# A change to a kernel

A Trainium2 kernel in Tile for eight cores. Each change is traced through the code before it is run; then its result is given, and at the end why.

## The inputs

From the reference program:

~~~python
D_MODEL = 1024
BATCH = 1
SEQ = 512
DEPTH = 1
MEM_LEN = 256
EPS = 1e-6
SSD_HEADS = 16
SSD_HEAD_DIM = 64
SSD_WIDTH = SSD_HEADS * SSD_HEAD_DIM
SSD_GROUPS = 4
SSD_STATE = 128
CONV_WIDTH = 4
SSD_CHUNK = 128
CONV_CH = SSD_WIDTH + 2 * SSD_GROUPS * SSD_STATE
DA_HEADS = 8
DA_HEAD_DIM = 64
DA_V_DIM = 2 * DA_HEAD_DIM
DA_WIDTH = DA_HEADS * DA_V_DIM
Q_BLOCK = 128
NUM_BUCKETS = 32
MAX_DISTANCE = 128
IN_SIZES = (SSD_WIDTH, CONV_CH, SSD_HEADS, DA_WIDTH, DA_WIDTH, DA_WIDTH)
IN_WIDTH = SSD_WIDTH + CONV_CH + SSD_HEADS + 3 * DA_WIDTH
MIX_WIDTH = SSD_WIDTH + DA_WIDTH
CROSS_HEADS = 4
CROSS_HEAD_DIM = D_MODEL // CROSS_HEADS
D_FF = 2816
kernel_name = 'hymba_ssd_diffattn_macaron_layer'
~~~

The reference program's inputs, by name, type and shape, before any split over the cores:

~~~text
x: bfloat16 [1, 512, 1024]
mem: bfloat16 [1, 256, 1024]
norm_ffn1_w: bfloat16 [1, 1024]
ffn1_w_in: bfloat16 [1, 1024, 5632]
ffn1_w_out: bfloat16 [1, 2816, 1024]
norm_mix_w: bfloat16 [1, 1024]
w_in_mix: bfloat16 [1, 1024, 6160]
conv_w: bfloat16 [1, 4, 2048]
conv_b: bfloat16 [1, 2048]
dt_bias: bfloat16 [1, 16]
a_log: bfloat16 [1, 16]
d_skip: bfloat16 [1, 16]
ssd_norm_w: bfloat16 [1, 1024]
lambda_q1: bfloat16 [1, 64]
lambda_k1: bfloat16 [1, 64]
lambda_q2: bfloat16 [1, 64]
lambda_k2: bfloat16 [1, 64]
subln_w: bfloat16 [1, 128]
rel_bias: bfloat16 [32, 8]
w_out_mix: bfloat16 [1, 2048, 1024]
norm_cross_w: bfloat16 [1, 1024]
norm_mem_w: bfloat16 [1, 1024]
w_cq: bfloat16 [1, 1024, 1024]
w_ck: bfloat16 [1, 1024, 1024]
w_cv: bfloat16 [1, 1024, 1024]
w_co: bfloat16 [1, 1024, 1024]
norm_ffn2_w: bfloat16 [1, 1024]
ffn2_w_in: bfloat16 [1, 1024, 5632]
ffn2_w_out: bfloat16 [1, 2816, 1024]
norm_final_w: bfloat16 [1024]
~~~

## The kernel

This version passes the check below.

~~~python
import math
import numpy as np
import concourse.bass as bass
from concourse import mybir
BF = mybir.dt.bfloat16
HF = mybir.dt.float16
F32 = mybir.dt.float32
I32 = mybir.dt.int32
AF = mybir.ActivationFunctionType
AL = mybir.AluOpType
AX = mybir.AxisListType
EPS = 1e-6
LAMBDA_INIT = 0.8 - 0.6 * math.exp(-0.0)
ALL8 = ("core_a", "core_b", "hbm")
NEG = -1.0e30
def input_shard_spec():
    return {
        "ffn1_w_out": (None, ALL8, None),
        "ffn2_w_out": (None, ALL8, None),
        "w_cq": (None, None, ("core_a", "core_b")),
        "w_ck": (None, None, ("core_a", "core_b")),
        "w_cv": (None, None, ALL8),
        "w_co": (None, ALL8, None),
        "rel_bias": (None, ALL8),
        "dt_bias": (None, ALL8),
        "a_log": (None, ALL8),
        "d_skip": (None, ALL8),
        "ssd_norm_w": (None, ALL8),
    }
def _const_table():
    t = np.zeros((128, 4 * 128 + 512 + 8 * 8), dtype=np.float32)
    r = np.arange(128)
    t[:, 0:128] = np.eye(128)
    t[:, 128:256] = np.eye(128)[::-1]
    t[:, 256:384] = (r[:, None] <= r[None, :])
    t[:, 384:512] = np.where(r[:, None] > r[None, :], NEG, 0.0)
    n = 511 - np.arange(512)
    nf = np.maximum(n, 1).astype(np.float32)
    large = 16 + (np.log(nf / np.float32(16)) / np.float32(math.log(8.0)) * np.float32(16)).astype(np.int32)
    bucket = np.where(n < 16, n, np.minimum(large, 31))
    t[bucket, 512 + np.arange(512)] = 1.0
    return t
def _pair_table():
    c = np.arange(8)
    return (c[:, None] // 2 == c[None, :] // 2).astype(np.float32)
def kernel(tc, ins, outs):
    import ml_dtypes
    nc = tc.nc
    out = outs[0]
    V, S, G, T = nc.vector, nc.scalar, nc.gpsimd, nc.tensor
    GROUPS = [list(range(8))]
    ctab = nc.inline_tensor(_const_table().astype(ml_dtypes.bfloat16), name="ctab")
    ptab = nc.inline_tensor(_pair_table(), name="ptab")
    brow_d = nc.dram_tensor("bias_row", [640], BF)
    with (
        tc.sbuf_pool(name="cst", bufs=1) as cp,
        tc.sbuf_pool(name="tmp", bufs=2) as tp,
        tc.psum_pool(name="ps", bufs=8) as pp,
    ):
        def ps():
            return pp.tile([128, 512], F32, name="ps", tag="ps")
        def psb():
            return pp.tile([128, 1024], HF, name="psb", tag="ps")
        def keep(shape, dt, name):
            return cp.tile(shape, dt, name=name)
        def tmp(shape, dt, name, bufs=None):
            return tp.tile(shape, dt, name=name, tag=name, **({} if bufs is None else {"bufs": bufs}))
        D = nc.sync.dma_start
        x_in = ins["x"][0]
        xh = [cp.tile([128, 2, 1024], BF, name=f"x{h}", tag="rows", bufs=2) for h in range(2)]
        ct = keep([128, 1088], BF, "ct")
        nc.scalar.dma_start(out=ct[:, 0:1024], in_=ctab[:, 0:1024])
        D(out=xh[0][:], in_=x_in[0:256, :].rearrange("(c p) d -> p c d", p=128))
        pid = nc.sync.partition_id()
        def nvec(name):
            t = keep([128, 8], BF, "v_" + name)
            nc.scalar.dma_start(out=t[:], in_=(ins[name][0] if len(ins[name].shape) == 2 else ins[name][:]).rearrange("(p k) -> p k", p=128))
            return t
        nw = {n: nvec(n) for n in ("norm_ffn1_w", "norm_mix_w", "norm_cross_w", "norm_mem_w", "norm_ffn2_w", "norm_final_w")}
        def kp(ap):
            return ap.rearrange("(p k) c -> p k c", p=128)
        def load_win(name):
            g = cp.tile([128, 8, 352], BF, name=name + "_g", tag="win_g")
            u = cp.tile([128, 8, 352], BF, name=name + "_u", tag="win_u")
            src = kp(ins[name][0])
            for k0 in (0, 4):
                D(out=g[:, k0:k0 + 4, :], in_=src[:, k0:k0 + 4, bass.ds(pid * 352, 352)])
                D(out=u[:, k0:k0 + 4, :], in_=src[:, k0:k0 + 4, bass.ds(pid * 352 + 2816, 352)])
            return g, u
        def load_wout(name):
            w = cp.tile([128, 3, 1024], BF, name=name, tag="wout")
            src = ins[name][0]
            D(out=w[:, 0:2, :], in_=src[0:256, :].rearrange("(j p) c -> p j c", p=128))
            D(out=w[0:96, 2, :], in_=src[256:352, :])
            return w
        w1 = load_win("ffn1_w_in")
        D(out=xh[1][:], in_=x_in[256:512, :].rearrange("(c p) d -> p c d", p=128))
        w1o = load_wout("ffn1_w_out")
        xr = keep([32, 2, 1024], BF, "xr")
        for h in range(2):
            for j in range(2):
                D(out=xr[16 * j:16 * j + 16, h, :], in_=x_in[bass.ds(pid * 16 + (256 * h + 128 * j), 16), :])
        wm = kp(ins["w_in_mix"][0])
        pair = pid // 2
        wT = keep([128, 8, 5, 128], BF, "wT")
        for i, off in ((1, 1024 + 1024 + pair * 128), (2, 1024 + 1536 + pair * 128), (0, 1024 + pid * 128)):
            D(out=wT[:, :, i, :], in_=wm[:, :, bass.ds(off, 128)])
        wZ = keep([128, 8, 258], BF, "wZ")
        D(out=wZ[:, :, 256:258], in_=wm[:, :, bass.ds(3072 + pid * 2, 2)])
        D(out=wZ[:, :, 0:128], in_=wm[:, :, bass.ds(pid * 128, 128)])
        D(out=wZ[:, :, 128:256], in_=wm[:, :, bass.ds(3088 + 2048 + pid * 128, 128)])
        for i, off in ((3, 3088 + pid * 128), (4, 3088 + 1024 + pid * 128)):
            D(out=wT[:, :, i, :], in_=wm[:, :, bass.ds(off, 128)])
        wmo = keep([128, 2, 1024], BF, "wmo")
        for i in range(2):
            D(out=wmo[:, i, :], in_=ins["w_out_mix"][0][bass.ds(pid * 128 + 1024 * i, 128), :])
        mem = cp.tile([128, 2, 1024], BF, name="mem", tag="rows", bufs=2)
        D(out=mem[:], in_=ins["mem"][0].rearrange("(c p) d -> p c d", p=128))
        wcq = keep([128, 8, 256], BF, "wcq")
        wck = keep([128, 8, 256], BF, "wck")
        wcv = keep([128, 8, 128], BF, "wcv")
        wco = keep([128, 1024], BF, "wco")
        D(out=wck[:], in_=kp(ins["w_ck"][0]))
        D(out=wcv[:], in_=kp(ins["w_cv"][0]))
        D(out=wcq[:], in_=kp(ins["w_cq"][0]))
        D(out=wco[:], in_=ins["w_co"][0])
        w2 = load_win("ffn2_w_in")
        w2o = load_wout("ffn2_w_out")
        pa = nc.scalar.partition_id()
        pra = pa // 2
        DS = nc.scalar.dma_start
        crow = keep([12, 128], BF, "crow")
        brow = keep([1, 3, 128], BF, "brow")
        for i, off in enumerate((pa * 128, 1024 + pra * 128, 1536 + pra * 128)):
            DS(out=crow[4 * i:4 * i + 4, :], in_=ins["conv_w"][0][:, bass.ds(off, 128)])
            DS(out=brow[:, i, :], in_=ins["conv_b"][0:1, bass.ds(off, 128)])
        dtb = keep([128, 2], BF, "dtb")
        alog = keep([128, 2], BF, "alog")
        dsk = keep([128, 2], BF, "dsk")
        for t, n in ((dtb, "dt_bias"), (alog, "a_log"), (dsk, "d_skip")):
            DS(out=t[:], in_=ins[n][0:1, :].broadcast_to([128, 2]))
        snw = keep([128, 1], BF, "snw")
        DS(out=snw[:], in_=ins["ssd_norm_w"][0].rearrange("(p o) -> p o", o=1))
        slw = keep([128, 1], BF, "slw")
        DS(out=slw[:], in_=ins["subln_w"][0].rearrange("(p o) -> p o", o=1))
        rb = keep([32, 1], BF, "rb")
        DS(out=rb[:], in_=ins["rel_bias"][:, :])
        lq = keep([128, 4, 64], BF, "lq")
        for i, n in enumerate(("lambda_q1", "lambda_k1", "lambda_q2", "lambda_k2")):
            DS(out=lq[:, i, :], in_=ins[n][0:1, :].broadcast_to([128, 64]))
        pm = keep([128, 8], F32, "pm")
        DS(out=pm[:], in_=ptab[bass.ds(pa, 1), :].broadcast_to([128, 8]))
        ident = ct[:, 0:128]
        antid = ct[:, 128:256]
        mneg = ct[:, 384:512]
        onehot = ct[0:32, 512:1024]
        rx = [[keep([128, 8, 256], HF, f"rx{i}{h}") for h in range(2)] for i in range(2)] * 2
        ev = [[keep([128, 8, 256], HF, f"ev{i}{h}") for h in range(2)] for i in range(2)]
        ev.append(ev[0])
        rss = [keep([128, 8, 2], F32, f"rss{h}") for h in range(2)]
        fin = [[keep([128, 1024], BF, f"fin{h}{j}") for j in range(2)] for h in range(2)]
        shared = [t[:] for r in rx[:2] + ev[:2] + fin for t in r] + [t[:] for t in rss]
        with tc.collective(replica_groups=GROUPS, shared_outs=shared, sems=20) as cc:
            sem = iter(cc.sems)
            def a2a(dst, src):
                s = next(sem)
                d = dst[:] if src.dtype == HF else dst[:].bitcast(BF)
                inc = cc.remote_dma_broadcast_einops(d, src, remote_sem=s, rearrange="R p S f -> S p R f")
                cc.wait_inc(s, inc, acquire=[d])
            def allg(dst, src, pattern="R p f -> S p R f"):
                s = next(sem)
                inc = cc.remote_dma_broadcast_einops(dst[:], src, remote_sem=s, repeat=pattern)
                cc.wait_inc(s, inc, acquire=[dst[:]])
            onesm = keep([128, 128], BF, "onesm")
            V.memset(onesm[:], 1.0 / 1024.0)
            ones_f = keep([128, 128], F32, "ones_f")
            V.memset(ones_f[:], 1.0)
            ones_r = keep([1, 256], BF, "ones_r")
            V.memset(ones_r[:], 1.0)
            idh = keep([128, 128], HF, "idh")
            V.tensor_copy(idh[:], ident)
            triu = keep([128, 128], F32, "triu")
            V.tensor_copy(triu[:], ct[:, 256:384])
            def rsqrt(v, n, tag, p=128):
                it = tmp([128, n], I32, "rsi" + tag)
                y = tmp([128, n], F32, "rsy" + tag)
                a = tmp([128, n], F32, "rsa" + tag)
                V.tensor_scalar(it[:p], v.bitcast(I32), 1, None, op0=AL.logical_shift_right)
                V.tensor_scalar(y[:p].bitcast(I32), it[:p], -1.0, float(0x5F3759DF), op0=AL.mult, op1=AL.add)
                for _ in range(2):
                    V.tensor_tensor(out=a[:p], in0=y[:p], in1=y[:p], op=AL.mult)
                    V.scalar_tensor_tensor(out=a[:p], in0=a[:p], scalar=-0.5, in1=v, op0=AL.mult, op1=AL.mult)
                    V.scalar_tensor_tensor(out=y[:p], in0=a[:p], scalar=1.5, in1=y[:p], op0=AL.add, op1=AL.mult)
                return y[:p]
            def evac(i, dst, src):
                if i % 2 == 0:
                    S.copy(dst, src)
                else:
                    V.tensor_copy(dst, src)
            def norm_rows(xt, wv, dst, tag):
                ss = tmp([128, 2], F32, "ss" + tag)
                for c in range(2):
                    junk = tmp([128, 1024], BF, "sqj", bufs=1)
                    S.activation(junk[:], xt[:, c, :], AF.Square, accum_out=ss[:, c:c + 1])
                v = tmp([128, 2], F32, "vv" + tag)
                V.tensor_scalar(v[:], ss[:], 1.0 / 1024.0, EPS, op0=AL.mult, op1=AL.add)
                r = rsqrt(v[:], 2, "2")
                xs = tmp([128, 2, 1024], HF, "xs", bufs=1)
                for c in range(2):
                    V.tensor_scalar(xs[:, c, :], xt[:, c, :], r[:, c:c + 1], None, op0=AL.mult)
                xv = xs[:].rearrange("p c (q m) -> p c m q", m=8)
                for m0 in (0, 4):
                    pt = psb()
                    pv = pt[:].rearrange("p (m t) -> p m t", m=4)
                    for m in range(4):
                        for c in range(2):
                            T.transpose(pv[:, m, c * 128:(c + 1) * 128], xv[:, c, m0 + m, :], idh[:])
                    V.tensor_tensor(out=dst[:, m0:m0 + 4, :], in0=pv,
                                    in1=wv[:, m0:m0 + 4].unsqueeze(2).broadcast_to([128, 4, 256]), op=AL.mult)
            def sec(ap):
                return ap.rearrange("p (q m) -> p m q", m=8)
            def out_proj(lhs_list, part):
                pv = part[:].rearrange("q s (m j p) -> q m j s p", m=8, j=2)
                for m in range(8):
                    po = ps()
                    for i, (w, r) in enumerate(lhs_list):
                        T.matmul(po[:, 0:256], sec(w)[:, m, :], r, start=i == 0, stop=i == len(lhs_list) - 1)
                    evac(m, pv[:, m], po[:, 0:256].rearrange("q (j s p) -> q j s p", j=2, s=8))
            def part_tile(dt=HF):
                return tmp([128, 8, 256], dt, "part", bufs=3)
            HID = ((0, 128), (128, 128), (256, 96))
            def ffn(win, wo, rhs, kouter, dt):
                g, u = win
                pgs = {}
                def mm(which, w, j, k):
                    o, n = HID[j]
                    if (which, j) not in pgs:
                        pgs[which, j] = ps()
                    T.matmul(pgs[which, j][:n, 0:256], w[:, k, o:o + n], rhs(k), start=k == 0, stop=k == 7)
                if kouter:
                    for k0 in (0, 4):
                        for which, w in (("g", g), ("u", u)):
                            for j in range(3):
                                for k in range(k0, k0 + 4):
                                    mm(which, w, j, k)
                hs = []
                for j, (o, n) in enumerate(HID):
                    if not kouter:
                        for k in range(8):
                            mm("g", g, j, k)
                        for k in range(8):
                            mm("u", u, j, k)
                    pg, pu = pgs["g", j], pgs["u", j]
                    th = tmp([128, 256], F32, "th")
                    S.activation(th[:n], pg[:n, 0:256], AF.Tanh, scale=0.5)
                    t = tmp([128, 256], F32, "gt")
                    V.scalar_tensor_tensor(out=t[:n], in0=th[:n], scalar=1.0, in1=pg[:n, 0:256], op0=AL.add, op1=AL.mult)
                    h = tmp([128, 256], dt, f"h{j}")
                    V.tensor_tensor(out=h[:n], in0=t[:n], in1=pu[:n, 0:256], op=AL.mult)
                    hs.append((wo[:n, j, :], h[:n]))
                part = part_tile(dt)
                out_proj(hs, part)
                return part
            xown = {}
            def bound(i, h, scale, wv, dst):
                p = ps()
                rv = rx[i][h][:] if i < 3 else rx[i][h][:].bitcast(BF)
                for r in range(8):
                    T.matmul(p[:, 0:256], ident, rv[:, r, :], start=r == 0, stop=r == 7)
                xn = tmp([128, 256], F32, f"xo{h}")
                V.scalar_tensor_tensor(out=xn[:], in0=p[:, 0:256], scalar=scale, in1=xown[h], op0=AL.mult, op1=AL.add)
                xown[h] = xn[:]
                sq = tmp([128, 256], BF, "sq")
                S.activation(sq[:], xn[:], AF.Square)
                u = tmp([128, 256], F32, "xu")
                G.tensor_tensor(out=u[:].rearrange("p (m t) -> p m t", m=8), in0=xn[:].rearrange("p (m t) -> p m t", m=8),
                                in1=wv[:].unsqueeze(2).broadcast_to([128, 8, 32]), op=AL.mult)
                pn = ps()
                for m in range(8):
                    T.matmul(pn[:, 0:32], onesm[:], sq[:, m * 32:(m + 1) * 32], start=m == 0, stop=m == 7)
                v = tmp([128, 32], F32, "bv")
                V.tensor_scalar(v[:], pn[:, 0:32], EPS, None, op0=AL.add)
                r = rsqrt(v[:], 32, "b")
                xb = tmp([128, 256], HF, "xb")
                V.tensor_tensor(out=xb[:].rearrange("p (m t) -> p m t", m=8), in0=u[:].rearrange("p (m t) -> p m t", m=8),
                                in1=r.unsqueeze(1).broadcast_to([128, 8, 32]), op=AL.mult)
                if dst is not None:
                    allg(dst, xb[:])
                else:
                    pt = psb()
                    for m in range(8):
                        T.transpose(pt[0:32, m * 128:(m + 1) * 128], xb[:, m * 32:(m + 1) * 32], idh[:])
                    fo = tmp([32, 1024], BF, "fo")
                    fv = fo[:].rearrange("t (q m) -> t m q", m=8)
                    pv = pt[0:32, :].rearrange("t (m q) -> t m q", m=8)
                    S.copy(fv[:, 0:4, :], pv[:, 0:4, :])
                    V.tensor_copy(fv[:, 4:8, :], pv[:, 4:8, :])
                    for j in range(2):
                        allg(fin[h][j], fo[16 * j:16 * j + 16, :], "R p f -> S (R p) f")
                        t0 = 256 * h + 128 * j
                        nc.sync.dma_start(out=out[0, t0:t0 + 128, :], in_=fin[h][j][:])
            def chunk_rhs(t):
                v = t[:].rearrange("q r (m j p) -> q m j r p", m=8, j=2)
                return lambda k: v[:, k]
            pcw = pp.tile([128, 1024], BF, name="pcw", tag="ps")
            T.transpose(pcw[:, 0:12], crow[:], ident[0:12, 0:12])
            cw = keep([128, 12], F32, "cw")
            V.tensor_scalar(cw[:], pcw[:, 0:12], 0.5, None, op0=AL.mult)
            diag = keep([128, 12, 128], BF, "diag")
            for i in range(12):
                G.tensor_scalar(diag[:, i, :], ident, cw[:, i:i + 1], None, op0=AL.mult)
            hb = keep([1, 3, 128], BF, "hb")
            G.tensor_scalar(hb[:], brow[:], 0.5, None, op0=AL.mult)
            V.tensor_scalar(wZ[:, :, 0:128], wZ[:, :, 0:128], 0.5, None, op0=AL.mult)
            abc = keep([128, 2], F32, "abc")
            S.activation(abc[:], alog[:], AF.Exp)
            V.tensor_scalar(abc[:], abc[:], -1.0, None, op0=AL.mult)
            slf = keep([128, 1], F32, "slf")
            V.tensor_scalar(slf[:], slw[:], 1.0 - LAMBDA_INIT, None, op0=AL.mult)
            snf = keep([128, 1], F32, "snf")
            V.tensor_copy(snf[:], snw[:])
            dskf = keep([128, 2], F32, "dskf")
            V.tensor_copy(dskf[:], dsk[:])
            lsum = keep([128, 2], F32, "lsum")
            for i in range(2):
                lj = tmp([128, 64], F32, "lj")
                V.scalar_tensor_tensor(out=lj[:], in0=lq[:, 2 * i, :], scalar=1.0, in1=lq[:, 2 * i + 1, :],
                                       op0=AL.mult, op1=AL.mult, accum_out=lsum[:, i:i + 1])
            lexp = keep([128, 2], F32, "lexp")
            S.activation(lexp[:], lsum[:], AF.Exp)
            nlam = keep([128, 1], F32, "nlam")
            V.tensor_tensor(out=nlam[:], in0=lexp[:, 1:2], in1=lexp[:, 0:1], op=AL.subtract)
            V.tensor_scalar(nlam[:], nlam[:], -LAMBDA_INIT, None, op0=AL.add)
            pb = ps()
            T.matmul(pb[0:1, :], rb[:], onehot, start=True, stop=True)
            gr = keep([1, 640], BF, "gr")
            V.memset(gr[:, 512:640], NEG)
            V.tensor_copy(gr[:, 0:512], pb[0:1, :])
            nc.scalar.dma_start(out=brow_d[:].unsqueeze(0), in_=gr[:])
            toep = keep([128, 512], BF, "toep")
            nc.scalar.dma_start(out=toep[:], in_=bass.AP(brow_d, 0, [[1, 128], [1, 512]]))
            for h in range(2):
                pt = pp.tile([128, 1024], BF, name="pxr", tag="ps")
                xv = xr[:, h, :].rearrange("t (q m) -> t m q", m=8)
                for m in range(8):
                    T.transpose(pt[:, m * 32:(m + 1) * 32], xv[:, m, :], ident[0:32, 0:32])
                xo = tmp([128, 256], F32, f"xo{h}")
                V.tensor_copy(xo[:], pt[:, 0:256])
                xown[h] = xo[:]
            ub = keep([128, 3, 516], HF, "ub")
            V.memset(ub[:, :, 0:3], 0.0)
            kT = keep([128, 512], HF, "kT")
            vtok = keep([128, 4, 128], HF, "vtok")
            states = {}
            def mixer(h):
                e = ev[0][h]
                rhs = chunk_rhs(e)
                ssm = {}
                cv = {}
                for i in (1, 2, 0):
                    p = ps()
                    for k in range(8):
                        T.matmul(p[:, 0:256], wT[:, k, i, :], rhs(k), start=k == 0, stop=k == 7)
                    evac(i, ub[:, i, 3 + 256 * h:259 + 256 * h], p[:, 0:256])
                xn2 = tmp([128, 8, 256], HF, "xn2", bufs=1)
                for j in range(2):
                    V.tensor_copy(xn2[:, :, 128 * j:128 * j + 128].rearrange("q m (r p) -> q m r p", r=8),
                                  e[:].rearrange("q r (m j p) -> q j m r p", m=8, j=2)[:, j])
                for i in (1, 2, 0):
                    p = ps()
                    T.matmul(p[:, 0:256], hb[:, i, :], ones_r[:], start=True, stop=False)
                    for w in range(4):
                        T.matmul(p[:, 0:256], diag[:, 4 * i + w, :], ub[:, i, 256 * h + w:256 * h + w + 256],
                                 start=False, stop=w == 3)
                    th = tmp([128, 256], F32, "th")
                    S.activation(th[:], p[:, 0:256], AF.Tanh)
                    c_ = tmp([128, 256], HF, f"cv{i}")
                    V.scalar_tensor_tensor(out=c_[:], in0=th[:], scalar=1.0, in1=p[:, 0:256], op0=AL.add, op1=AL.mult)
                    cv[i] = c_
                zs = []
                dx = tmp([128, 2, 2], F32, "dx")
                for c in range(2):
                    p = ps()
                    for k in range(8):
                        T.matmul(p[:, 0:258], xn2[:, k, c * 128:(c + 1) * 128], wZ[:, k, :], start=k == 0, stop=k == 7)
                    V.tensor_tensor(out=dx[:, c, :], in0=p[:, 256:258], in1=dtb[:], op=AL.add)
                    S.copy(vtok[:, 2 * h + c, :], p[:, 128:256])
                    th = tmp([128, 128], F32, "thz")
                    S.activation(th[:], p[:, 0:128], AF.Tanh)
                    z = tmp([128, 128], F32, f"zs{c}")
                    V.scalar_tensor_tensor(out=z[:], in0=th[:], scalar=1.0, in1=p[:, 0:128], op0=AL.add, op1=AL.mult)
                    zs.append(z)
                dn = tmp([128, 2, 2], F32, "dn")
                V.scalar_tensor_tensor(out=dn[:], in0=dx[:], scalar=-1.0, in1=dx[:], op0=AL.mult, op1=AL.min)
                S.activation(dn[:], dn[:], AF.Exp)
                S.activation(dn[:], dn[:], AF.Ln, bias=1.0)
                dt = tmp([128, 2, 2], F32, "dt")
                V.scalar_tensor_tensor(out=dt[:], in0=dx[:], scalar=0.0, in1=dn[:], op0=AL.max, op1=AL.add)
                la = tmp([128, 2, 2], F32, "la")
                V.tensor_tensor(out=la[:], in0=dt[:], in1=abc[:].unsqueeze(1).broadcast_to([128, 2, 2]), op=AL.mult)
                qT = tmp([128, 256], HF, "qT")
                for i in (3, 4):
                    p = ps()
                    for k in range(8):
                        T.matmul(p[:, 0:256], wT[:, k, i, :], rhs(k), start=k == 0, stop=k == 7)
                    if i == 3:
                        S.mul(qT[:], p[:, 0:256], 0.125)
                    else:
                        S.copy(kT[:, 256 * h:256 * h + 256], p[:, 0:256])
                pst = ps()
                laf = la[:].rearrange("p c k -> p (c k)")
                T.matmul(pst[:, 0:4], triu[:], laf, start=True, stop=True)
                T.matmul(pst[:, 4:8], ones_f[:], laf, start=True, stop=True)
                st = tmp([128, 12], F32, "st")
                V.tensor_copy(st[:, 0:8], pst[:, 0:8])
                V.tensor_tensor(out=st[:, 8:12], in0=st[:, 4:8], in1=st[:, 0:4], op=AL.subtract)
                es = tmp([128, 12], F32, "es")
                S.activation(es[:], st[:], AF.Exp)
                nl = tmp([128, 4], F32, "nl")
                V.tensor_scalar(nl[:], st[:, 0:4], -1.0, None, op0=AL.mult)
                ss = tmp([128, 2], F32, "ssy")
                yg = []
                for c in range(2):
                    gc = 2 * h + c
                    tsl = slice(c * 128, (c + 1) * 128)
                    pt = psb()
                    T.transpose(pt[:, 0:128], cv[0][:, tsl], idh[:])
                    if gc < 3:
                        T.transpose(pt[:, 128:256], cv[1][:, tsl], idh[:])
                    xb_ = tmp([128, 256], HF, "xbt")
                    nb = 256 if gc < 3 else 128
                    S.copy(xb_[:, 0:nb], pt[:, 0:nb])
                    xtok, btok = xb_[:, 0:128], xb_[:, 128:256]
                    xt3 = xtok.rearrange("p (k d) -> p k d", k=2)
                    xdt = tmp([128, 128], HF, "xdt")
                    V.tensor_tensor(out=xdt[:].rearrange("p (k d) -> p k d", k=2), in0=xt3,
                                    in1=dt[:, c, :].unsqueeze(2).broadcast_to([128, 2, 64]), op=AL.mult)
                    xd = tmp([128, 128], F32, "xd")
                    G.tensor_tensor(out=xd[:].rearrange("p (k d) -> p k d", k=2), in0=xt3,
                                    in1=dskf[:].unsqueeze(2).broadcast_to([128, 2, 64]), op=AL.mult)
                    pcum = ps()
                    for k in range(2):
                        T.matmul(pcum[:, k * 128:(k + 1) * 128], la[:, c, k:k + 1].broadcast_to([128, 128]), triu[:],
                                 start=True, stop=False)
                        T.matmul(pcum[:, k * 128:(k + 1) * 128], ident, mneg, start=False, stop=True)
                    ed = tmp([128, 2, 128], HF, "ed")
                    for k in range(2):
                        S.activation(ed[:, k, :], pcum[:, k * 128:(k + 1) * 128], AF.Exp, bias=nl[:, 2 * c + k:2 * c + k + 1])
                    pcb = ps()
                    T.matmul(pcb[:, 0:128], cv[1][:, tsl], cv[2][:, tsl], start=True, stop=True)
                    mt = tmp([128, 2, 128], HF, "mt")
                    V.tensor_tensor(out=mt[:], in0=ed[:], in1=pcb[:, 0:128].unsqueeze(1).broadcast_to([128, 2, 128]), op=AL.mult)
                    py = ps()
                    for k in range(2):
                        T.matmul(py[:, k * 64:(k + 1) * 64], mt[:, k, :], xdt[:, k * 64:(k + 1) * 64], start=True, stop=True)
                    y = tmp([128, 128], F32, "ysd")
                    V.tensor_tensor(out=y[:], in0=xd[:], in1=py[:, 0:128], op=AL.add)
                    if gc > 0:
                        po = ps()
                        T.matmul(po[:, 0:128], cv[2][:, tsl], states[gc][:], start=True, stop=True)
                        for k in range(2):
                            V.scalar_tensor_tensor(out=y[:, k * 64:(k + 1) * 64], in0=po[:, k * 64:(k + 1) * 64],
                                                   scalar=es[:, 2 * c + k:2 * c + k + 1], in1=y[:, k * 64:(k + 1) * 64],
                                                   op0=AL.mult, op1=AL.add)
                    if gc < 3:
                        xde = tmp([128, 128], HF, "xde")
                        V.tensor_tensor(out=xde[:].rearrange("p (k d) -> p k d", k=2),
                                        in0=xdt[:].rearrange("p (k d) -> p k d", k=2),
                                        in1=es[:, 8 + 2 * c:10 + 2 * c].unsqueeze(2).broadcast_to([128, 2, 64]), op=AL.mult)
                        pS = ps()
                        T.matmul(pS[:, 0:128], btok, xde[:], start=True, stop=True)
                        sn = keep([128, 128], HF, f"state{gc}")
                        if gc == 0:
                            S.copy(sn[:], pS[:, 0:128])
                        else:
                            for k in range(2):
                                V.scalar_tensor_tensor(out=sn[:, k * 64:(k + 1) * 64], in0=states[gc][:, k * 64:(k + 1) * 64],
                                                       scalar=es[:, 4 + 2 * c + k:5 + 2 * c + k], in1=pS[:, k * 64:(k + 1) * 64],
                                                       op0=AL.mult, op1=AL.add)
                        states[gc + 1] = sn
                    y2 = tmp([128, 128], HF, f"yg{c}")
                    V.tensor_tensor(out=y2[:], in0=y[:], in1=zs[c][:], op=AL.mult)
                    jk = tmp([128, 128], BF, "jk")
                    S.activation(jk[:], y2[:], AF.Square, accum_out=ss[:, c:c + 1])
                    yg.append(y2)
                allg(rss[h], ss[:])
                yT = tmp([128, 2, 256], HF, "yT")
                pto = psb()
                for c in range(2):
                    gq = 2 * h + c
                    nk = (gq + 1) * 128
                    nm = tmp([128, 2], F32, "nm")
                    lsm = tmp([128, 2], F32, "lsm")
                    ee = []
                    pl = [ps(), ps()]
                    for k in range(2):
                        T.matmul(pl[k][:, 0:nk], qT[64 * k:64 * k + 64, c * 128:(c + 1) * 128], kT[64 * k:64 * k + 64, 0:nk],
                                 start=True, stop=False)
                        T.matmul(pl[k][:, 0:nk], antid, toep[:, 384 - 128 * gq:512], start=False, stop=True)
                    for k in range(2):
                        V.reduce_max(nm[:, k:k + 1], pl[k][:, 0:nk], axis=AX.X, negate=True)
                        e_ = tmp([128, 512], HF, f"ea{k}")
                        S.activation(e_[:, 0:nk], pl[k][:, 0:nk], AF.Exp, bias=nm[:, k:k + 1], accum_out=lsm[:, k:k + 1])
                        ee.append(e_)
                    rl = tmp([128, 2], F32, "rl")
                    V.reciprocal(rl[:], lsm[:])
                    V.tensor_tensor(out=rl[:, 1:2], in0=rl[:, 1:2], in1=nlam[:], op=AL.mult)
                    V.tensor_scalar(ee[1][:, 0:nk], ee[1][:, 0:nk], rl[:, 1:2], None, op0=AL.mult)
                    wt = tmp([128, 512], HF, "wt")
                    V.scalar_tensor_tensor(out=wt[:, 0:nk], in0=ee[0][:, 0:nk], scalar=rl[:, 0:1], in1=ee[1][:, 0:nk],
                                           op0=AL.mult, op1=AL.add)
                    pt = psb()
                    for b in range(gq + 1):
                        T.transpose(pt[:, b * 128:(b + 1) * 128], wt[:, b * 128:(b + 1) * 128], idh[:])
                    wTt = tmp([128, 512], HF, "wTt")
                    S.copy(wTt[:, 0:nk], pt[:, 0:nk])
                    po = ps()
                    for b in range(gq + 1):
                        T.matmul(po[:, 0:128], wTt[:, b * 128:(b + 1) * 128], vtok[:, b, :], start=b == 0, stop=b == gq)
                    jk = tmp([128, 128], BF, "jk")
                    so = tmp([128, 1], F32, "so")
                    S.activation(jk[:], po[:, 0:128], AF.Square, accum_out=so[:])
                    v = tmp([128, 1], F32, "vo")
                    V.tensor_scalar(v[:], so[:], 1.0 / 128.0, EPS, op0=AL.mult, op1=AL.add)
                    r = rsqrt(v[:], 1, "o")
                    on = tmp([128, 128], HF, "on")
                    V.tensor_scalar(on[:], po[:, 0:128], r, None, op0=AL.mult)
                    T.transpose(pto[:, c * 128:(c + 1) * 128], on[:], idh[:])
                S.mul(yT[:, 1, :], pto[:, 0:256], slf[:])
                sm = tmp([128, 2, 8], F32, "sm")
                V.tensor_tensor(out=sm[:], in0=rss[h][:].rearrange("p r c -> p c r"),
                                in1=pm[:].unsqueeze(1).broadcast_to([128, 2, 8]), op=AL.mult)
                sg = tmp([128, 2], F32, "sg")
                V.reduce_sum(sg[:], sm[:], axis=AX.X)
                V.tensor_scalar(sg[:], sg[:], 1.0 / 256.0, EPS, op0=AL.mult, op1=AL.add)
                r = rsqrt(sg[:], 2, "2")
                pty = psb()
                for c in range(2):
                    yn = tmp([128, 128], HF, "yn")
                    V.tensor_scalar(yn[:], yg[c][:], r[:, c:c + 1], None, op0=AL.mult)
                    T.transpose(pty[:, c * 128:(c + 1) * 128], yn[:], idh[:])
                S.mul(yT[:, 0, :], pty[:, 0:256], snf[:])
                part = part_tile()
                out_proj([(wmo[:, 0, :], yT[:, 0, :]), (wmo[:, 1, :], yT[:, 1, :])], part)
                return part
            ckT = keep([128, 2, 256], HF, "ckT")
            cvt = keep([128, 2, 128], HF, "cvt")
            def memory():
                mT = keep([128, 8, 256], HF, "mT")
                norm_rows(mem, nw["norm_mem_w"], mT, "m")
                for j in range(2):
                    p = ps()
                    for k in range(8):
                        T.matmul(p[:, 0:256], wck[:, k, j * 128:(j + 1) * 128], mT[:, k, :], start=k == 0, stop=k == 7)
                    S.copy(ckT[:, j, :], p[:, 0:256])
                for j in range(2):
                    p = ps()
                    for k in range(8):
                        T.matmul(p[:, 0:128], mT[:, k, j * 128:(j + 1) * 128], wcv[:, k, :], start=k == 0, stop=k == 7)
                    S.copy(cvt[:, j, :], p[:, 0:128])
            def cross(h):
                rhs = chunk_rhs(ev[1][h])
                cq = tmp([128, 2, 256], HF, "cq")
                for j in range(2):
                    p = ps()
                    for k in range(8):
                        T.matmul(p[:, 0:256], wcq[:, k, j * 128:(j + 1) * 128], rhs(k), start=k == 0, stop=k == 7)
                    S.mul(cq[:, j, :], p[:, 0:256], 1.0 / 16.0)
                wTc = tmp([128, 2, 256], HF, "wTc")
                pt = psb()
                for c in range(2):
                    p = ps()
                    for j in range(2):
                        T.matmul(p[:, 0:256], cq[:, j, c * 128:(c + 1) * 128], ckT[:, j, :], start=j == 0, stop=j == 1)
                    nm = tmp([128, 1], F32, "cnm")
                    V.reduce_max(nm[:], p[:, 0:256], axis=AX.X, negate=True)
                    e_ = tmp([128, 256], HF, "ce")
                    ls = tmp([128, 1], F32, "cls")
                    S.activation(e_[:], p[:, 0:256], AF.Exp, bias=nm[:], accum_out=ls[:])
                    V.reciprocal(ls[:], ls[:])
                    V.tensor_scalar(e_[:], e_[:], ls[:], None, op0=AL.mult)
                    for b in range(2):
                        T.transpose(pt[:, b * 256 + c * 128:b * 256 + (c + 1) * 128], e_[:, b * 128:(b + 1) * 128], idh[:])
                V.tensor_copy(wTc[:], pt[:, 0:512].rearrange("p (b t) -> p b t", b=2))
                p = ps()
                for b in range(2):
                    T.matmul(p[:, 0:256], cvt[:, b, :], wTc[:, b, :], start=b == 0, stop=b == 1)
                oT = tmp([128, 256], HF, "coT")
                S.copy(oT[:], p[:, 0:256])
                part = part_tile()
                out_proj([(wco[:], oT[:])], part)
                return part
            xnT = [keep([128, 8, 256], HF, f"xnT{h}") for h in range(2)]
            H = (0, 1)
            for h in H:
                norm_rows(xh[h], nw["norm_ffn1_w"], xnT[h], "x")
                part = ffn(w1, w1o, lambda k, h=h: xnT[h][:, k, :], kouter=h == 0, dt=HF)
                a2a(rx[0][h], part[:])
            memory()
            for h in H:
                bound(0, h, 0.25, nw["norm_mix_w"], ev[0][h])
                part = mixer(h)
                a2a(rx[1][h], part[:])
            for h in H:
                bound(1, h, 1.0, nw["norm_cross_w"], ev[1][h])
                part = cross(h)
                a2a(rx[2][h], part[:])
            for h in H:
                bound(2, h, 1.0, nw["norm_ffn2_w"], ev[2][h])
                part = ffn(w2, w2o, chunk_rhs(ev[2][h]), kouter=False, dt=BF)
                a2a(rx[3][h], part[:])
            for h in H:
                bound(3, h, 0.25, nw["norm_final_w"], None)
~~~

## The check

Each version is built for the chip and then run in the instruction-level simulator with its race detector on. The run must end, and the outputs must be finite and agree with the reference within bounds. A version can fail by a data race, a semaphore race, a deadlock, NaN or inf, wrong values, a read of memory that it has not written, or a refusal by the build. The simulator fills memory that was never written with NaN and refuses most reads of bytes that still belong to an earlier tile. Tile gives a tile its slot at its first write; tiles of one tag take their slots in the order in which the code first writes them, while other ready work may be reordered; a deadlock over slots is found when the kernel is built.

## Change 1, to the kernel above

~~~diff
--- before.py
+++ after.py
@@ -13,6 +13,9 @@
 LAMBDA_INIT = 0.8 - 0.6 * math.exp(-0.0)
 ALL8 = ("core_a", "core_b", "hbm")
 NEG = -1.0e30
+ONE = {"cv0", "cv1", "cv2", "zs0", "zs1", "qT", "yT", "xu", "wTc", "cq", "xb", "sq", "h0", "h1", "h2", "coT", "yg0",
+       "yg1", "wTt", "fo", "lj"}
+BOTH = {"xs", "sqj"}
 def input_shard_spec():
     return {
         "ffn1_w_out": (None, ALL8, None),
@@ -55,15 +58,20 @@
     with (
         tc.sbuf_pool(name="cst", bufs=1) as cp,
         tc.sbuf_pool(name="tmp", bufs=2) as tp,
-        tc.psum_pool(name="ps", bufs=8) as pp,
+        tc.psum_pool(name="ps", bufs=4) as pp,
     ):
+        lane = [0]
         def ps():
-            return pp.tile([128, 512], F32, name="ps", tag="ps")
-        def psb():
-            return pp.tile([128, 1024], HF, name="psb", tag="ps")
+            return pp.tile([128, 512], F32, name="ps", tag=f"ps{lane[0]}")
+        def psb(dt=HF):
+            return pp.tile([128, 1024], dt, name="psb", tag=f"ps{lane[0]}")
         def keep(shape, dt, name):
             return cp.tile(shape, dt, name=name)
         def tmp(shape, dt, name, bufs=None):
+            if bufs is None:
+                bufs = 1 if name in ONE else 2
+            if name not in BOTH:
+                name = f"{name}_{lane[0]}"
             return tp.tile(shape, dt, name=name, tag=name, **({} if bufs is None else {"bufs": bufs}))
         D = nc.sync.dma_start
         x_in = ins["x"][0]
@@ -96,7 +104,7 @@
         w1 = load_win("ffn1_w_in")
         D(out=xh[1][:], in_=x_in[256:512, :].rearrange("(c p) d -> p c d", p=128))
         w1o = load_wout("ffn1_w_out")
-        xr = keep([32, 2, 1024], BF, "xr")
+        xr = tp.tile([32, 2, 1024], BF, name="xr", tag="part_1", bufs=1)
         for h in range(2):
             for j in range(2):
                 D(out=xr[16 * j:16 * j + 16, h, :], in_=x_in[bass.ds(pid * 16 + (256 * h + 128 * j), 16), :])
@@ -158,8 +166,9 @@
         ev = [[keep([128, 8, 256], HF, f"ev{i}{h}") for h in range(2)] for i in range(2)]
         ev.append(ev[0])
         rss = [keep([128, 8, 2], F32, f"rss{h}") for h in range(2)]
-        fin = [[keep([128, 1024], BF, f"fin{h}{j}") for j in range(2)] for h in range(2)]
-        shared = [t[:] for r in rx[:2] + ev[:2] + fin for t in r] + [t[:] for t in rss]
+        fin = [[ev[0][h][:].bitcast(BF).rearrange("q r t -> q (r t)")[:, 1024 * j:1024 * j + 1024] for j in range(2)]
+               for h in range(2)]
+        shared = [t[:] for r in rx[:2] + ev[:2] for t in r] + [t[:] for t in rss]
         with tc.collective(replica_groups=GROUPS, shared_outs=shared, sems=20) as cc:
             sem = iter(cc.sems)
             def a2a(dst, src):
@@ -169,8 +178,8 @@
                 cc.wait_inc(s, inc, acquire=[d])
             def allg(dst, src, pattern="R p f -> S p R f"):
                 s = next(sem)
-                inc = cc.remote_dma_broadcast_einops(dst[:], src, remote_sem=s, repeat=pattern)
-                cc.wait_inc(s, inc, acquire=[dst[:]])
+                inc = cc.remote_dma_broadcast_einops(dst, src, remote_sem=s, repeat=pattern)
+                cc.wait_inc(s, inc, acquire=[dst])
             onesm = keep([128, 128], BF, "onesm")
             V.memset(onesm[:], 1.0 / 1024.0)
             ones_f = keep([128, 128], F32, "ones_f")
@@ -227,7 +236,7 @@
                         T.matmul(po[:, 0:256], sec(w)[:, m, :], r, start=i == 0, stop=i == len(lhs_list) - 1)
                     evac(m, pv[:, m], po[:, 0:256].rearrange("q (j s p) -> q j s p", j=2, s=8))
             def part_tile(dt=HF):
-                return tmp([128, 8, 256], dt, "part", bufs=3)
+                return tmp([128, 8, 256], dt, "part", bufs=1)
             HID = ((0, 128), (128, 128), (256, 96))
             def ffn(win, wo, rhs, kouter, dt):
                 g, u = win
@@ -285,7 +294,7 @@
                 V.tensor_tensor(out=xb[:].rearrange("p (m t) -> p m t", m=8), in0=u[:].rearrange("p (m t) -> p m t", m=8),
                                 in1=r.unsqueeze(1).broadcast_to([128, 8, 32]), op=AL.mult)
                 if dst is not None:
-                    allg(dst, xb[:])
+                    allg(dst[:], xb[:])
                 else:
                     pt = psb()
                     for m in range(8):
@@ -298,11 +307,11 @@
                     for j in range(2):
                         allg(fin[h][j], fo[16 * j:16 * j + 16, :], "R p f -> S (R p) f")
                         t0 = 256 * h + 128 * j
-                        nc.sync.dma_start(out=out[0, t0:t0 + 128, :], in_=fin[h][j][:])
+                        nc.sync.dma_start(out=out[0, t0:t0 + 128, :], in_=fin[h][j])
             def chunk_rhs(t):
                 v = t[:].rearrange("q r (m j p) -> q m j r p", m=8, j=2)
                 return lambda k: v[:, k]
-            pcw = pp.tile([128, 1024], BF, name="pcw", tag="ps")
+            pcw = psb(BF)
             T.transpose(pcw[:, 0:12], crow[:], ident[0:12, 0:12])
             cw = keep([128, 12], F32, "cw")
             V.tensor_scalar(cw[:], pcw[:, 0:12], 0.5, None, op0=AL.mult)
@@ -340,7 +349,8 @@
             toep = keep([128, 512], BF, "toep")
             nc.scalar.dma_start(out=toep[:], in_=bass.AP(brow_d, 0, [[1, 128], [1, 512]]))
             for h in range(2):
-                pt = pp.tile([128, 1024], BF, name="pxr", tag="ps")
+                lane[0] = h
+                pt = psb(BF)
                 xv = xr[:, h, :].rearrange("t (q m) -> t m q", m=8)
                 for m in range(8):
                     T.transpose(pt[:, m * 32:(m + 1) * 32], xv[:, m, :], ident[0:32, 0:32])
@@ -362,7 +372,7 @@
                     for k in range(8):
                         T.matmul(p[:, 0:256], wT[:, k, i, :], rhs(k), start=k == 0, stop=k == 7)
                     evac(i, ub[:, i, 3 + 256 * h:259 + 256 * h], p[:, 0:256])
-                xn2 = tmp([128, 8, 256], HF, "xn2", bufs=1)
+                xn2 = cp.tile([128, 8, 256], HF, name=f"xn2{h}", tag=f"xnT{h}")
                 for j in range(2):
                     V.tensor_copy(xn2[:, :, 128 * j:128 * j + 128].rearrange("q m (r p) -> q m r p", r=8),
                                   e[:].rearrange("q r (m j p) -> q j m r p", m=8, j=2)[:, j])
@@ -483,7 +493,7 @@
                     jk = tmp([128, 128], BF, "jk")
                     S.activation(jk[:], y2[:], AF.Square, accum_out=ss[:, c:c + 1])
                     yg.append(y2)
-                allg(rss[h], ss[:])
+                allg(rss[h][:], ss[:])
                 yT = tmp([128, 2, 256], HF, "yT")
                 pto = psb()
                 for c in range(2):
@@ -546,7 +556,7 @@
             ckT = keep([128, 2, 256], HF, "ckT")
             cvt = keep([128, 2, 128], HF, "cvt")
             def memory():
-                mT = keep([128, 8, 256], HF, "mT")
+                mT = cp.tile([128, 8, 256], HF, name="mT", tag="xnT1")
                 norm_rows(mem, nw["norm_mem_w"], mT, "m")
                 for j in range(2):
                     p = ps()
@@ -590,24 +600,30 @@
                 part = part_tile()
                 out_proj([(wco[:], oT[:])], part)
                 return part
-            xnT = [keep([128, 8, 256], HF, f"xnT{h}") for h in range(2)]
+            xnT = [cp.tile([128, 8, 256], HF, name=f"xnT{h}", tag=f"xnT{h}") for h in range(2)]
             H = (0, 1)
             for h in H:
+                lane[0] = h
                 norm_rows(xh[h], nw["norm_ffn1_w"], xnT[h], "x")
                 part = ffn(w1, w1o, lambda k, h=h: xnT[h][:, k, :], kouter=h == 0, dt=HF)
                 a2a(rx[0][h], part[:])
+            lane[0] = 1
             memory()
             for h in H:
+                lane[0] = h
                 bound(0, h, 0.25, nw["norm_mix_w"], ev[0][h])
                 part = mixer(h)
                 a2a(rx[1][h], part[:])
             for h in H:
+                lane[0] = h
                 bound(1, h, 1.0, nw["norm_cross_w"], ev[1][h])
                 part = cross(h)
                 a2a(rx[2][h], part[:])
             for h in H:
+                lane[0] = h
                 bound(2, h, 1.0, nw["norm_ffn2_w"], ev[2][h])
                 part = ffn(w2, w2o, chunk_rhs(ev[2][h]), kouter=False, dt=BF)
                 a2a(rx[3][h], part[:])
             for h in H:
+                lane[0] = h
                 bound(3, h, 0.25, nw["norm_final_w"], None)
~~~

### Trace

1. Hunks in the diff's order.
 - `ONE`, `BOTH`: two name sets, read by `tmp`.
 - PSUM pool `bufs=8` becomes 4; `ps`/`psb` take tag `ps{lane}`. `tmp` chooses 1 or 2 slots and appends the lane to the name, except `xs`, `sqj`.
 - `xr` moves from `cst` into tag `part_1`, one slot.
 - `fin` becomes four bf16 views of `ev[0][h]` and leaves `shared`.
 - `allg` takes an AP; the calls in `bound` and `mixer` pass `[:]`.
 - `part_tile` goes from 3 shared slots to 1 per lane.
 - The output DMA reads `fin[h][j]` directly; `pcw` and the two transposes of `xr` use `psb(BF)`.
 - `xn2` goes to tag `xnT{h}`, `mT` to `xnT1`, and the `xnT` tiles to tags of their own.
 - `lane[0] = h` is set in every phase loop, and `lane[0] = 1` before `memory()`.

2. PSUM size. Two tags of 4 slots make 8 banks. `[128, 512]` F32 is 2048 bytes, and `[128, 1024]` HF or BF is also 2048. The total is 8 × 2 KiB, what the Trainium skill's PSUM page gives per partition. Both lanes occur, so the pool is exactly full and not over.

3. The first `ffn` call, with `kouter=True`, lane 0. The loop `for k0 in (0, 4): for which ...: for j in range(3)` opens six tiles: g0, g1, g2, u0, u1, u2. Tag `ps0` has four slots. Can u1 ever be written?
 - g0, g1, g2 and u0 take the slots; u1 waits for a release.
 - The matmuls k=4..7 of g0 and u0 stand later in the code, but they open no tile. They need `xnT[0][:, 4:8]`, whose transposes used `ps0` before g0, and weights loaded by input DMAs. They are ready work that may run ahead of u1.
 - Then `S.activation(th[:n], pg...)`, the V op into `t`, and `h = t * pu` finish j=0. They need `th`, `gt` (2 slots each) and `h0` (1 slot), all free. This releases g0 and u0, and u1 and u2 take those slots.
 - The first `po` of `out_proj` follows and needs h0, h1, h2, which need nothing later.
 So this closes, but only because reordering is permitted; with strict code order on TensorE it would be a cycle.

4. Other PSUM peaks per lane.
 - `ffn` with `kouter=False`: pg and pu per j; at most four for two j's.
 - SSD chunk: first writes go pt, pcum, pcb, py, po, pS. `po` needs one slot back; `S.copy(xb_...)` releases pt with no need of po. pS gets pcum's slot after the two `Exp`. For gc=0 there is no po.
 - Attention: `pto` is first written by the transpose of `on`, after po of c=0 was read. In c=1, pto, pl0, pl1 and pt make four; po needs a fifth, and pl0/pl1 are released by the `Exp`, which precedes wt, hence pt. It closes.
 - `cross`: pt is first written after p of c=0; pt and p of c=1 are two, with the `p` for `cvt` after. It closes.
 - `bound`: p, pn and, at the end, pt. `pty` is one tile.
 - Setup: pcw, pb and the lane 0 transpose of `xr` precede the first norm in `ps0` and need only input DMAs.

5. Single-slot tags in `tmp`. Does any need two live at once? `cv0..2`, `zs0/1`, `yg0/1`, `qT`, `yT`, `cq`, `wTc`, `coT`, `fo` are made once per lane. `wTt` is made at c=0 and c=1, and the c=0 tile dies with its `po` matmuls, before anything needs the second. `xb`, `sq`, `xu` are one per `bound`; the next `bound` follows the exchange. `h0..h2` are read by `out_proj` and reused in the second ffn. `lj` has no reader. None needs two.
 `xo{h}` keeps 2 slots: the new `xn` is written while `xown[h]` is read, so two suffice.

6. `part` with one slot per lane. In lane 0, the part of ffn1 is sent by `a2a`; the next write is in `mixer(0)`, after `bound(0, 0)`, which has received everyone's part. The slot's release depends on the send reading it, an accessor of the tile. Sending needs peers ready on `rx`, never this core's next part. No cycle.
 `xr` is first in `part_1`: 2 × 1024 × 2 = 4096 bytes, as is part. It is read by the transposes for h=0 and h=1, both in setup, before ffn1 of h=1 writes its part. The name `part_1` equals what `tmp` forms from `part` and lane 1, both with `bufs=1`.

7. `xnT` tags in `cst`, one slot each. Order in `xnT1`: xnT[1], mT, xn2 of h=1. Order in `xnT0`: xnT[0], xn2 of h=0. xnT[1] dies with ffn1 of h=1, before `memory()`; mT dies with the ckT and cvt matmuls; xn2 is written in `mixer(1)`. No predecessor's last reader depends on its successor. The lambda keeps the old tile object per h, so no name is read wrongly.

8. `fin` over `ev[0][h]`. `ev` has 8 × 256 = 2048 two-byte columns; slices 0:1024 and 1024:2048 are disjoint. `ev[2]` is `ev[0]`, so ffn2 reads these bytes through `chunk_rhs(ev[2][h])`. Can a peer's final row land while this core still multiplies?
 - The peer sends `fo` after `bound(3, h)`, whose p sums all eight sections of `rx[3][h]`.
 - This core's section is its part, made by `out_proj` from h0..h2, which needed every k of `ev[2][h]`.
 So every read precedes the send by data flow. Each slice goes through `allg` with `acquire=[dst]`, and the output DMA reads after it. The j=1 write and the j=0 output DMA touch different columns.
 Shape: `fo[16*j:16*j+16]` is 16 × 1024, and eight of them fill 128 × 1024; the bitcast is between two 2-byte types, and `a2a` already uses `bitcast(BF)` on shared tiles. `ev` stays in `shared`. How the builder treats a slice of a shared tile is not shown.

9. Semaphores: a2a 8, allg in `bound` 6, `rss` 2, fin 4: 20, as `sems=20`. Unchanged.

10. SBUF, since lanes duplicate tags. Bytes per partition, tiles padded to 32.
 - `cst`: rows 8192, ct 2176, norm vectors 192, win 11264, wout 6144, wT 10240, wZ 4128, wmo 4096, cross weights 12288, small loads 1760, rx 16384, ev 16384, rss 128, constants 2048, cw/diag/hb and scalars 4128, gr and toep 2304, ub/kT/vtok/states 5920, ckT/cvt 1536, xnT 8192. Sum 117504.
 - One lane of `tmp`: part 4096, rsqrt 1152, ssx/vvx 128, th/gt 4096, h 1536, xo 2048, sq/xu/bv/xb/fo 4352, cv 1536, dx..la 256, thz/zs 2048, qT 512, st/es/nl/ssy 384, xbt/xdt/xd/ed/mt/ysd/xde 6144, yg/jk 1024, yT 1024, nm/lsm/rl 192, ea 4096, wt/wTt 3072, so/vo/on 640, sm/sg/yn 704, cross 3712. Sum 42752; twice is 85504. With lj 256, ssm/vvm 128, xs 4096 and sqj 2048: 92032.
 - Total 209536. The Trainium skill's SBUF page leaves 224 − 16, about 208 KiB. About 3,300 remain. It fits, narrowly.

11. Lane bookkeeping. `xo` is created in setup with lane h, so `xo1` is under `xo1_1` as in `bound(.., 1, ..)`. `xs` and `sqj` are shared in code order h=0, h=1, memory; each releases through transposes in an earlier-opened bank, or with no reader. No cross-lane cycle.

12. Weighing. No arithmetic changed, only where tiles live. The riskiest places are u1 in step 3, closed by the ready k=4..7 matmuls of g0 and u0, and `fin` over `ev[0][h]`, closed by `bound(3, h)` needing this core's part. The narrow space sum and the builder's handling of a shared slice leave some doubt. The forecast is a pass.

Verdict before the run: it passes the check (chance of passing: 80 in 100).

### Result

The version passed the check.

## Why change 1 passed

A near version deadlocked:

~~~text
concourse.bass_interp.DeadlockException: Deadlock detected!
Tile xo0_0_701 (needed by I-702, InstTensorScalarPtr from kernel.py::280) is waiting for a slot of tag 'xo0_0' (without tag= or offset=, a tile's tag is its name) of pool 'tmp' (bufs=1); all of that tag's slots are held by xo0_0_277.
Tile xo1_1_1109 (needed by I-1110, InstTensorScalarPtr from kernel.py::280) is waiting for a slot of tag 'xo1_1' (without tag= or offset=, a tile's tag is its name) of pool 'tmp' (bufs=1); all of that tag's slots are held by xo1_1_288.
If the tiles on a line above must be live at the same time, raise bufs= for their tag or give some of them another tag.
[cut]
~~~

From that version to this one:

~~~diff
--- before.py
+++ after.py
@@ -15,5 +15,5 @@
 NEG = -1.0e30
 ONE = {"cv0", "cv1", "cv2", "zs0", "zs1", "qT", "yT", "xu", "wTc", "cq", "xb", "sq", "h0", "h1", "h2", "coT", "yg0",
-       "yg1", "wTt", "xo0", "xo1", "fo", "lj"}
+       "yg1", "wTt", "fo", "lj"}
 BOTH = {"xs", "sqj"}
 def input_shard_spec():
~~~

The easiest place to break is `xo0`/`xo1`. In `bound`, `V.scalar_tensor_tensor(out=xn[:], ..., in1=xown[h], ...)` writes the new tile and reads the old one of the same tag in one instruction. With one slot, the new tile cannot be placed until the old one is released, and its release waits for that very instruction.

The line `bufs = 1 if name in ONE else 2` gives `xo0` and `xo1` two slots, because `ONE` here leaves them out. The near version has them in `ONE`, the only difference. Its message fits: `xo0_0_701`, needed by I-702, an InstTensorScalarPtr, waits while `xo0_0_277` holds the slot, likely the tile written in setup by `V.tensor_copy(xo[:], pt[:, 0:256])`. `xo1_1` does the same on the other lane. The rule comes from the code's one-instruction read and write and from the message, which says to raise `bufs=`. Tile found that cycle while building, so that version was never run.

The other tight place is the first `ffn`: six open accumulators on four slots of `ps0`. The k=4..7 matmuls of g0 and u0 are ready, so they can run and free two slots. The pass agrees with this; a strict order there was not run.

On a chip. No chip run of this version is shown, and a pass in the simulator leaves that open.

The trace in hindsight. The forecast was right. Step 5 decided it: "the new `xn` is written while `xown[h]` is read, so two suffice", which is exactly what the near version lacks. Steps 3 and 8 carry the other two real risks.

The sum of step 10 recounts to 117504 + 92032 = 209536 bytes, about 3,300 under about 212,800, and step 9 to 8 + 6 + 2 + 4 = 20 semaphores.

Step 8 left one point to the unseen builder, a slice of a shared tile as the destination; the pass settles that this is accepted. It also settles the narrow space fit and u1 in step 3.

To carry over. When a change cuts a tag to one slot, look for an instruction that writes a new tile of the tag while reading the previous one, as `xn` does with `xown[h]`: that tag needs two slots.
